# A change to a kernel

A Trainium2 kernel in Tile. Each change is traced through the code before it is run; then its result is given, and at the end why.

## The inputs

From the reference program:

~~~python
D_MODEL = 1024
BATCH = 1
SEQ = 256
DEPTH = 2
MEM_LEN = 256
HEAD_DIM = 64
LRU_WIDTH = 256
LRU_BLOCKS = 4
LRU_BLOCK = LRU_WIDTH // LRU_BLOCKS
CONV_WIDTH = 4
LRU_C = 8.0
FOX_HEADS = 8
FOX_WIDTH = FOX_HEADS * HEAD_DIM
RET_HEADS = 4
RET_WIDTH = RET_HEADS * HEAD_DIM
MIX_WIDTH = LRU_WIDTH + FOX_WIDTH + RET_WIDTH
SPLIT_SIZES = (LRU_WIDTH, LRU_WIDTH, FOX_WIDTH, FOX_WIDTH, FOX_WIDTH, FOX_HEADS, RET_WIDTH, RET_WIDTH, RET_WIDTH, RET_WIDTH)
IN_WIDTH = sum(SPLIT_SIZES)
CROSS_HEADS = 4
CROSS_HEAD_DIM = D_MODEL // CROSS_HEADS
D_FF = ((8 * D_MODEL + 3 * 256 - 1) // (3 * 256)) * 256
Q_BLOCK = 128
RET_CHUNK = 128
ROPE_THETA = 10000.0
EPS = 1e-6
NSA_HEADS = 8
NSA_KV_HEADS = 2
CMP_LEN = 32
CMP_STRIDE = 16
CMP_HIDDEN = 256
SLC_LEN = 64
SLC_TOPN = 16
NSA_WINDOW = 512
FORCE_SCORE = 1e4
SB_HEADS = 4
SWA_HEADS = 4
SWA_KV_HEADS = 2
SWA_WINDOW = 128
NUM_BUCKETS = 32
MAX_DISTANCE = 128
N_BIAS_HEADS = NSA_HEADS + SWA_HEADS
D_FF_2 = 2816
NORM_EPS = 1e-6
def setup_inputs(seed=0):
    out = dict(first_inputs(seed))
    for name, value in second_inputs(seed + 1).items():
        if name != "x":
            out[name + "_2"] = value
    return out
def setup_inputs(seed=0):
    import zlib
    import numpy as np
    out = dict(_drawn_inputs(seed))
    spreads = {}
    factors = {'post_mix_g': 2.709,
     'b_rg': 8.0,
     'b_ig': 8.0,
     'pre_cross_g': 3.152,
     'post_cross_g': 2.76,
     'pre_ffn_g': 2.673,
     'post_ffn_g': 3.909,
     'ffn1_norm_2': 8.0,
     'mix_norm_2': 8.0,
     'nsa_q_norm_2': 8.0,
     'nsa_k_norm_2': 8.0,
     'nsa_cmp_k_w1_2': 2.901,
     'nsa_cmp_k_w2_2': 2.865,
     'swa_q_norm_2': 8.0,
     'swa_k_norm_2': 8.0,
     'swa_sinks_2': 42.338,
     'ffn2_norm_2': 8.0}
    for name, (base, spread) in spreads.items():
        noise = np.random.default_rng([zlib.crc32(name.encode()), seed]).standard_normal(out[name].shape)
        drawn = base * np.exp(spread * noise) if base else spread * noise
        out[name] = __import__('jax').numpy.asarray(drawn.astype(out[name].dtype))
    for name, factor in factors.items():
        out[name] = (out[name] * factor).astype(out[name].dtype)
    return out
~~~

## The kernel

This version passes the check below. Parts that the changes do not touch are left out, as marked.

~~~python
import math
from contextlib import ExitStack
import concourse.bass as bass
import concourse.tile as tile
from concourse import mybir
from concourse._compat import with_exitstack
F32 = mybir.dt.float32
F32R = mybir.dt.float32r
BF16 = mybir.dt.bfloat16
I32 = mybir.dt.int32
AF = mybir.ActivationFunctionType
ALU = mybir.AluOpType
AX = mybir.AxisListType
PSUM = bass.MemoryType.PSUM
DRAM = bass.MemoryType.DRAM
DEPTH, D, S, P = 2, 1024, 256, 128
FF = 2816
EPS = 1e-6
NEG = -1e30
NPIECE = 6
# ... lines 21 to 37 left out
class Weights:
    def __init__(self, nc, ctx, tc):
        self.nc = nc
        self.raw_pool = ctx.enter_context(tc.tile_pool(name="w_raw", bufs=NRAW))
# ... lines 42 to 47 stand in the diff
            a = min(a_chunk, k1 - k)
            ci = len(self.chunks)
            self.chunks.append((ap[k * P : (k + a) * P, c0:c1].rearrange("(a p) n -> p a n", p=P), a, b))
            for j in range(0, a, a_piece):
                n = min(a_piece, a - j)
                self.pieces.append([ci, j, n, b, split, j + n >= a, None, list(range(k + j, k + j + n))])
    def start(self, n):
        self.raw = {}
        for _ in range(n):
# ... lines 57 to 66 left out
    def _make_upto(self, n):
        nc = self.nc
        n = min(n, len(self.pieces))
        while self.made < n:
            p = self.pieces[self.made]
            ci, j, a, b, split, last = p[:6]
            if ci >= self.loaded:
                return
            raw = self.raw[ci][:, j : j + a, :]
            if split:
                hi = self.pool.tile([P, PIECE], F32R, tag="hi", name=f"whi{self.made}")
                lo = self.pool.tile([P, PIECE], F32R, tag="lo", name=f"wlo{self.made}")
                flat = raw.rearrange("p a n -> p (a n)")
                nc.scalar.copy(hi[:, : a * b], flat)
                nc.vector.tensor_sub(lo[:, : a * b], flat, hi[:, : a * b].bitcast(F32))
                p[6] = (hi[:, : a * b].rearrange("p (a n) -> p a n", a=a), lo[:, : a * b].rearrange("p (a n) -> p a n", a=a))
                if last:
                    self.made += 1
                    del self.raw[ci]
                    self._load()
                    continue
            else:
                p[6] = (raw, None)
            self.made += 1
    def take(self):
        i = self.taken
        self.taken += 1
# ... lines 94 to 99 stand in the diff
        p = self.pieces[i]
        if not p[4] and p[5]:
# ... lines 102 to 108 stand in the diff
    def dump(name, ap):
        if dbg and name in dbg:
            nc.sync.dma_start(dbg[name], ap)
    ctx.enter_context(tc.manual_schedule())
    count = [0]
    def nm(s):
        count[0] += 1
        return f"{s}_{count[0]}"
    cpool = ctx.enter_context(tc.tile_pool(name="const", bufs=1))
    W = Weights(nc, ctx, tc)
    tpool = ctx.enter_context(tc.tile_pool(name="tpool", bufs=2))
    gpool = ctx.enter_context(tc.tile_pool(name="gpool", bufs=2))
# ... lines 121 to 134 stand in the diff
        hi = tpool.tile([P, 8, S], F32R, tag="thi", name=nm("thi"))
        lo = tpool.tile([P, 8, S], F32R, tag="tlo", name=nm("tlo"))
        return Split(hi, lo)
    def put(dst_hi, dst_lo, src, engine=None):
        nc.scalar.copy(dst_hi, src)
        nc.vector.tensor_sub(dst_lo, src, dst_hi.bitcast(F32))
    sides = []
    def side(gen):
        sides.append(gen)
    def pump(n=3):
        moved = False
        for g in list(sides[:n]):
            try:
                next(g)
            except StopIteration:
                sides.remove(g)
            moved = True
        return moved
    def need(T, kt, t):
        while (kt, t) not in T.ready:
# ... lines 155 to 159 left out
        nc.tensor.matmul(ps, xhi, whi, start=start, stop=False)
        nc.tensor.matmul(ps, xhi, wlo, start=False, stop=False)
        nc.tensor.matmul(ps, xlo, whi, start=False, stop=stop)
    def mm_nat(dst, T, t, piece, first, last):
        hi, lo, kts, _ = piece
# ... lines 165 to 172 left out
    def nat_blocks(T, blocks, skew=0):
        seq = []
        for n, mk, cb in blocks:
            seq += [(i, n, mk, cb, {}) if i == 0 else (i, n, mk, cb, None) for i in range(n)]
        state = {}
        cur = None
        items = []
        for i, n, mk, cb, st in seq:
            if st is not None:
                cur = {"dst": None, "mk": mk}
            items.append((i, n, cb, cur))
        def run(item, piece, t):
            i, n, cb, st = item
            if st["dst"] is None:
                st["dst"] = st["mk"]()
            mm_nat(st["dst"][0], T, t, piece, i == 0, i == n - 1)
            if t == 1 and i == n - 1 and cb:
                cb(st["dst"][1])
        held = []
        for k in range(min(skew, len(items))):
            piece = W.take()
            if k == skew - 1:
                need(T, 7, 1)
            run(items[k], piece, 0)
            held.append(piece)
        for k, piece in enumerate(held):
            run(items[k], piece, 1)
            W.done(piece[3])
            pump()
        for k in range(len(held), len(items)):
            piece = W.take()
            run(items[k], piece, 0)
            run(items[k], piece, 1)
            W.done(piece[3])
            pump()
# ... lines 208 to 210 left out
    def stat_block(T, npieces, ncb, cb, dst=None):
        a = dst if dst is not None else acc()
        for i in range(npieces):
            piece = W.take()
            hi, lo, kts, idx = piece
            for j, kt in enumerate(kts):
                need(T, kt, 0)
                need(T, kt, 1)
                for c in range(ncb):
                    ps = a[:, c * S : (c + 1) * S]
                    cs = slice(c * P, (c + 1) * P)
                    first, last = i == 0 and j == 0, i == npieces - 1 and j == len(kts) - 1
# ... lines 223 to 228 left out
    def out_rows(kt_of, npieces, tail, chain, early=False):
        accs = (acc(), acc())
        dst = lambda t, c, e: accs[t][:, c:e]
        held = []
        for i in range(npieces):
            hi, lo, kts, idx = W.take()
            T, base = kt_of(kts[0])
            piece = (hi, lo, [k - base for k in kts], idx)
            if i < npieces - tail:
                for t in (0, 1):
                    mm_nat(dst, T, t, piece, i == 0, False)
                W.done(idx)
                pump()
            else:
                mm_nat(dst, T, 0, piece, i == 0, i == npieces - 1)
# ... lines 244 to 274 stand in the diff
            if not early:
# ... lines 276 to 281 stand in the diff
        t = pool.tile([P, hi_ - lo_], F32, tag=f"c_{name}", name=nm(name), bufs=1)
        nc.sync.dma_start(t, cst[:, lo_:hi_])
        return t
    ident = const(cpool, "ident")
# ... lines 286 to 289 left out
    def bcast_row(pool, row, n, tag, bufs=None):
# ... lines 291 to 305 left out
        ps = aux()
# ... lines 307 to 314 left out
        def __init__(self, g_row, T=None):
# ... lines 316 to 358 left out
        for c0, c1 in FBLOCKS:
# ... lines 360 to 362 left out
    def ffn(T, chain_maker, n_fill):
        with tc.tile_pool(name=nm("ffn"), bufs=2) as fp:
# ... lines 365 to 367 left out
            hold = {}
            def gate_done(a):
# ... lines 370 to 395 left out
            for c0, c1 in FBLOCKS:
                n = c1 - c0
                np_ = 4 if n == 512 else 2
# ... lines 399 to 405 stand in the diff
        w = I["w_in"][l]
        for c0 in (1536, 2568):
            W.plan(w, c0, c0 + 512, 0, 8, 4, 2)
        W.plan(w, 2048, 2056, 0, 8, 8, 8)
        for c0 in (1024, 512, 0, 2056):
# ... lines 411 to 432 left out
    def mixer1(l, T, cos, sin, next_maker):
        with tc.tile_pool(name=nm("mix1"), bufs=2) as mp:
            one = lambda shape, tag, dt=F32: mp.tile(shape, dt, tag=tag, name=nm(tag), bufs=1)
# ... lines 436 to 493 left out
                    sc = mp.tile([P, 384], F32, tag="sc", name=nm("sc"))
# ... lines 495 to 610 left out
            def ret():
# ... lines 612 to 614 left out
                ry = one([P, 2, S], "thr")
                for t in (0, 1):
                    ps = aux()
                    for c in range(4):
# ... lines 619 to 625 stand in the diff
                    if i < 3:
                        decays.append(load_decay(i + 1))
                    if i >= 1:
                        h = i - 1
                        pv(ob.rearrange("p (t n) -> p t n", t=2)[:, :, h * 64 : h * 64 + 64], st.pop(h), rvg[:, :, h * 64 : h * 64 + 64])
                    if i < 4:
                        b, r = i // 2, (i % 2) * 64
                        rs = slice(r, r + 64)
# ... lines 634 to 685 left out
        ps = aux()
# ... lines 687 to 691 left out
    def pv(dst, w, v):
        nc.tensor.matmul(dst[:, 0, :], w[0], v[:, 0, :], start=True, stop=True)
        nc.tensor.matmul(dst[:, 1, :], w[1], v[:, 0, :], start=True, stop=False)
        nc.tensor.matmul(dst[:, 1, :], w[2], v[:, 1, :], start=False, stop=True)
    def plan_cross(l):
        plan_fill(units["cross", l])
        for c0 in range(0, D, 256):
# ... lines 699 to 751 left out
    def cross(l, T, next_maker):
        with tc.tile_pool(name=nm("cross"), bufs=2) as mp:
            def load_kv(h):
                out_ = []
                for kind in ("k", "v"):
                    t = mp.tile([P, 2, S], F32, tag=f"m{kind}", name=nm(f"m{kind}"))
                    nc.sync.dma_start(t.rearrange("p b n -> p (b n)"), kvd[l, kind][h])
# ... lines 759 to 764 stand in the diff
                if h < 3:
                    kv[h + 1] = load_kv(h + 1)
                ps = aux()
# ... lines 768 to 770 left out
                ngm, sums = sm(2, "ngm"), sm(2, "csum")
                nc.vector.tensor_reduce(ngm, ps.rearrange("p (t k) -> p t k", t=2), axis=AX.X, op=ALU.max, negate=True)
                pr = mp.tile([P, 2, S], F32, tag="cpr", name=nm("cpr"))
# ... lines 774 to 780 left out
                ps = aux()
                for t in (0, 1):
                    for c in (0, 1):
                        nc.tensor.transpose(ps[:, c * S + t * P : c * S + (t + 1) * P], pr[:, t, c * P : (c + 1) * P], ident)
# ... lines 785 to 791 stand in the diff
                ov = ob.rearrange("p (d q) -> p d q", d=2)
                put(O.hi[:, 2 * h : 2 * h + 2, :], O.lo[:, 2 * h : 2 * h + 2, :], ov)
                for kt in (2 * h, 2 * h + 1):
                    O.ready.add((kt, 0))
                    O.ready.add((kt, 1))
            def q_done(h):
                def f(a):
                    qT = mp.tile([P, 2, S], F32, tag="cqT", name=nm("cqT"))
                    nc.scalar.activation(qT.rearrange("p c q -> p (c q)"), a[:, :512], AF.Copy, scale=1.0 / 16)
                    side(head(h, qT))
                return f
# ... lines 803 to 809 stand in the diff
        pi_ = cpool.tile([P, 2], I32, tag="pos_i", name="pos_i")
        pf = cpool.tile([P, 2], F32, tag="pos_f", name="pos_f")
        nc.sync.dma_start(pi_, I["positions"][0].rearrange("(t p) -> p t", p=P))
        fr = const(cpool, "freq")
# ... lines 814 to 816 left out
        for dst, shift in ((sin, 0.0), (cos, 0.25)):
# ... lines 818 to 824 left out
            c1 = 6.28125
            c2 = float(int((TWO_PI - c1) * 2 ** 20)) / 2 ** 20
            for c in (c1, c2, TWO_PI - c1 - c2):
                nc.vector.scalar_tensor_tensor(a, n, -c, a, op0=ALU.mult, op1=ALU.add)
            if shift:
                nc.vector.tensor_scalar(a, a, TWO_PI * shift, None, op0=ALU.add)
# ... lines 831 to 895 stand in the diff
            wv = one([P, 2, P], "wv")
            vsw = one([P, 2, 2, P], "vsw")
            qT = one([P, 4, S], "qT")
            kT = one([P, 2, S], "kT")
            wqT = one([P, 2, S], "wqT")
            wkT = one([P, S], "wkT")
            gate = one([P, 2, 24], "gate")
# ... lines 903 to 906 left out
            nsnk = one([P, 4], "nsnk")
            nc.vector.tensor_scalar(nsnk, snk, -1.0, None, op0=ALU.mult)
            gd = lambda t_: t_.rearrange("p (a d) -> p a d", d=64)
            halves = lambda a: a.rearrange("p (t n) -> p t n", t=2)
            def load_bias(h):
# ... lines 912 to 919 stand in the diff
                return sc
            def scores(q, k, rs):
                ps = aux()
# ... lines 923 to 933 stand in the diff
            def svwq_done(a):
                v = halves(a)
                nc.scalar.copy(sv, v[:, :, :S])
                hold["wqk"] = w = t4()
                for t in (0, 1):
                    nc.scalar.copy(w[:, t * 384 : t * 384 + S].rearrange("p (r g d) -> p g r d", r=2, g=2),
                                   v[:, t, S:].rearrange("p (g r d) -> p g r d", g=2, r=2))
            def wkv_done(a):
                v = halves(a)
# ... lines 943 to 950 stand in the diff
                s12, r12 = sm(12, "s12"), sm(12, "r12")
                yield
                nc.vector.tensor_reduce(s12, gd(sq), axis=AX.X, op=ALU.add)
                rsqrt_eps(r12, s12, 1.0 / 64)
                nc.vector.tensor_tensor(gd(sq), gd(w), r12.unsqueeze(2).to_broadcast([P, 12, 64]), op=ALU.mult)
# ... lines 956 to 964 left out
                ngm, sums = mp.tile([P, 8], F32, tag="wng", name=nm("wng")), mp.tile([P, 8], F32, tag="wsm", name=nm("wsm"))
                bias = [load_bias(8)]
                st = {}
                for i in range(4 + 3):
# ... lines 969 to 985 stand in the diff
                                        snk.unsqueeze(2).to_broadcast([P, 4, 2]), op=ALU.add)
# ... lines 987 to 993 stand in the diff
                for t in (0, 1):
                    to_T(Y, halves(y)[:, t, :], t, 6, 2)
            def sqk_done(a):
# ... lines 997 to 1003 stand in the diff
                st = {}
                for i in range(4 + 3):
# ... lines 1006 to 1012 stand in the diff
                        z, s = st.pop(i - 2)
                        ps = aux()
# ... lines 1015 to 1019 left out
                        st["w", i - 2] = z
                    if i < 4:
                        b, rs = i // 2, slice((i % 2) * 64, (i % 2) * 64 + 64)
# ... lines 1023 to 1029 stand in the diff
                        nc.scalar.activation(s, z, AF.Abs)
                        nc.scalar.activation(s, s, AF.Exp, scale=-1.0)
                        nc.scalar.activation(s, s, AF.Ln, bias=1.0)
# ... lines 1033 to 1039 stand in the diff
            def nq_done(a):
                n = t4()
                nc.scalar.activation(n, a, AF.Square)
                s16, r16 = sm(16, "s16"), sm(16, "r16")
                nc.vector.tensor_reduce(s16, gd(n), axis=AX.X, op=ALU.add)
# ... lines 1045 to 1056 left out
            def nkv_done(a):
# ... lines 1058 to 1064 left out
                nc.vector.tensor_copy(vsw[:, 0], v[:, :, 384:])
            def nwin_done(a):
                v = halves(a)
                kk = hold["kk"]
                nc.vector.tensor_copy(kk[:, :, 1, :], v[:, :, :P])
# ... lines 1070 to 1075 stand in the diff
                yield
                pos = pcol(l, 20, 16)
                for k in (0, 1):
                    ps = aux()
                    for g in (0, 1):
                        for t in (0, 1):
                            nc.tensor.transpose(ps[:, g * S + t * P : g * S + (t + 1) * P], halves(d)[:, t, (2 * k + g) * P : (2 * k + g + 1) * P], ident)
                    for g in (0, 1):
                        for u in (0, 1):
                            rs = slice(u * 64, u * 64 + 64)
                            base = ps[rs, g * S + u : g * S + S]
                            win = bass.AP(tensor=base.tensor, offset=base.offset, ap=[list(base.ap[0]), [2, 16], [16, 15]])
                            nc.vector.tensor_tensor(blocks[rs, k, :, g * 15 : g * 15 + 15], win, pos[rs].unsqueeze(2).to_broadcast([64, 16, 15]), op=ALU.add)
                    yield
                hold["blocks_ready"] = True
            def compress_mm():
                while "blocks_ready" not in hold:
                    assert pump()
                for k in (0, 1):
                    ps = aux()
                    for i in (0, 1):
                        raw, _, kts, idx = W.take()
# ... lines 1098 to 1101 left out
                        W.done(idx)
                    hh, th = mp.tile([P, 2, 30], F32, tag="hh", name=nm("hh")), mp.tile([P, 2, 30], F32, tag="hth", name=nm("hth"))
                    v = ps[:, :60].rearrange("p (b m) -> p b m", b=2)
                    nc.scalar.activation(hh, v, AF.Copy, scale=0.5)
# ... lines 1106 to 1112 stand in the diff
                sq = t2()
                nc.scalar.activation(sq, kv, AF.Square)
                nc.vector.tensor_scalar(gate, gate, 0.5, 0.5, op0=ALU.mult, op1=ALU.add)
                yield
                s8, r8 = sm(8, "s8"), sm(8, "r8")
                nc.vector.tensor_reduce(s8, gd(sq), axis=AX.X, op=ALU.add)
                rsqrt_eps(r8, s8, 1.0 / 64)
                nc.vector.tensor_tensor(gd(kv), gd(kv), r8.unsqueeze(2).to_broadcast([P, 8, 64]), op=ALU.mult)
                yield
                ps = aux()
                for b in (0, 1):
                    for t in (0, 1):
# ... lines 1125 to 1171 stand in the diff
                    nc.tensor.matmul(ps[:, t * S : (t + 1) * S], pcT[:, t * P : (t + 1) * P], vbd[:, g * S : (g + 1) * S], start=True, stop=True)
                nc.vector.tensor_tensor(y, ps, y, op=ALU.add)
                yield
                for t in (0, 1):
# ... lines 1176 to 1183 stand in the diff
                kbd, vmask, valid = const(mp, "kbd"), const(mp, "vbd"), const(mp, "cvalid")
                bc = one([P, S], "bc")[:, :240]
                nc.sync.dma_start(bc, bcmp)
                hk, tk = hold["hid", 0]
                hv, tv = hold["hid", 1]
# ... lines 1189 to 1243 left out
                pcT = hold["pcT"] = one([P, S], "bc")
                nc.scalar.copy(pcT, ps[:, :S])
                yield
            th = []
            def gate_done(a):
# ... lines 1249 to 1260 stand in the diff
                dst = lambda t, c, e: accs[t][:, c:e]
                held = [W.take() for _ in range(n)]
                for t in (0, 1):
                    for i, (hi, lo, kts, idx) in enumerate(held):
                        mm_nat(dst, Y, t, (hi, lo, [kt0 + k for k in kts], idx), i == 0, i == n - 1)
                        if t == 1:
                            W.done(idx)
                            pump()
                    m = merged[t]
                    for c in (0, 1):
                        cs = slice(c * 512, (c + 1) * 512)
                        gt = halves(th[g0 + c])[:, t, :]
                        if first:
                            nc.vector.scalar_tensor_tensor(m[:, cs], gt, 1.0, accs[t][:, cs], op0=ALU.add, op1=ALU.mult)
                        else:
# ... lines 1276 to 1282 stand in the diff
            up(0, 4, 4, False)
            def merged_T(t):
                to_T(M, merged[t], t, 0, 4)
                yield
                to_T(M, merged[t][:, 512:], t, 4, 4)
# ... lines 1288 to 1294 stand in the diff
        return chain.next
    stop = upto if upto is not None else 10 ** 9
    units = {("mixer1", 0): 5, ("cross", 0): 3, ("ffn", 0): 1, ("next", 0): 1, ("mixer1", 1): 3, ("cross", 1): 3, ("ffn", 1): 0, ("next", 1): 0}
# ... lines 1298 to 1327 left out
    for _ in range(NRAW - 1):
# ... lines 1329 to 1339 left out
    if phases[0][0] == "mixer1":
        mem["pool"] = block1.enter_context(tc.tile_pool(name="mem", bufs=1))
# ... lines 1342 to 1348 stand in the diff
        elif ph == "cross":
            cur = cross(l, cur.T, maker(i))
        elif ph == "ffn":
# ... lines 1352 to 1360 stand in the diff
                cur = ffn(cur.T, maker(i), 0)
# ... lines 1362 to 1401 left out
    c32 = np.zeros((32, 863), np.float32)
    c32[bucket(rev), np.arange(383)] = 1.0
    c32[bucket(fwd), 383 + np.arange(480)] = 1.0
    um = np.zeros((12, 383), np.float32)
# ... lines 1406 to 1429 left out
    data = {name: _np.ascontiguousarray(inputs[name]) for name in _INS}
# ... lines 1431 to 1440 left out
~~~

## The check

Each version is built for the chip and then run in the instruction-level simulator with its race detector on. The run must end, and the outputs must be finite and agree with the reference within bounds. A version can fail by a data race, a semaphore race, a deadlock, NaN or inf, wrong values, a read of memory that it has not written, or a refusal by the build. The simulator fills memory that was never written with NaN and refuses most reads of bytes that still belong to an earlier tile. Tile gives a tile its slot at its first write; tiles of one tag take their slots in the order in which the code first writes them, while other ready work may be reordered; a deadlock over slots is found when the kernel is built. The race detector takes semaphore waits and drains, with what follows from them, as order. Queue order serves between TensorE's matmuls and transposes, except in the row-tile case below; on another engine it does not order a compute instruction's write after an earlier compute instruction's read, whatever the distance. It also counts as data races, when nothing orders them, two engines on one PSUM bank and 32-partition quadrant, reads included; two matmuls from different row tiles of one tiling mode into one bank and quadrant; and two Pool instructions in which different Q7 cores both read or both write the same 16 partitions, the cores being counted from each operand's start partition. A wait on an engine's compute instruction covers its earlier compute instructions. Most reads of SBUF or PSUM bytes last written under another tensor's name are refused, padding included.

## Change 1, to the kernel above

~~~diff
--- before.py
+++ after.py
@@ -42,6 +42,7 @@
         self.pool = ctx.enter_context(tc.tile_pool(name="w_split", bufs=NPIECE))
         self.chunks, self.pieces = [], []
         self.loaded = self.made = self.taken = self.done_n = 0
+        self.limit = None
     def plan(self, ap, c0, c1, k0, k1, a_chunk, a_piece, split=True):
         b = c1 - c0
         for k in range(k0, k1, a_chunk):
@@ -94,6 +95,12 @@
         self._make_upto(i + 1)
         assert self.made > i, "a piece is asked for before its buffers are free"
         return self.pieces[i][6] + (self.pieces[i][7], i)
+    def refill(self):
+        n = self.done_n + NPIECE - 1
+        self._make_upto(n if self.limit is None else min(n, self.limit))
+    def allow(self, n):
+        self.limit = None if n is None else self.made + n
+        self.refill()
     def done(self, i):
         assert i == self.done_n
         self.done_n += 1
@@ -102,7 +109,7 @@
             del self.raw[p[0]]
             self._load()
         p[6] = None
-        self._make_upto(self.done_n + NPIECE - 1)
+        self.refill()
 @with_exitstack
 def tile_two_blocks(ctx, tc, I, out, upto=None, dbg=None, start=0):
     nc = tc.nc
@@ -121,14 +128,14 @@
     small = ctx.enter_context(tc.tile_pool(name="small", bufs=4))
     ps_acc = ctx.enter_context(tc.tile_pool(name="ps_acc", bufs=2, space=PSUM))
     ps_aux = ctx.enter_context(tc.tile_pool(name="ps_aux", bufs=2, space=PSUM))
-    ps_o = ctx.enter_context(tc.tile_pool(name="ps_o", bufs=2, space=PSUM))
+    ps_o = ctx.enter_context(tc.tile_pool(name="ps_o", bufs=1, space=PSUM))
     dpool = ctx.enter_context(tc.tile_pool(name="dram", bufs=1, space=DRAM))
     def acc():
         return ps_acc.tile([P, 1024], F32, tag="acc", name=nm("acc"))
     def aux():
         return ps_aux.tile([P, 512], F32, tag="aux", name=nm("aux"))
-    def obank():
-        return ps_o.tile([P, 512], F32, tag="o", name=nm("o"))
+    def obank(tag="o0"):
+        return ps_o.tile([P, 512], F32, tag=tag, name=nm("o"))
     def sm(n, tag="sm"):
         return small.tile([P, n], F32, tag=f"{tag}{n}", name=nm(tag))
     def split_T():
@@ -244,31 +251,39 @@
                 held.append((T, piece, i))
         steps = chain.pre(0, accs[0])
         for T, piece, i in held:
-            next(steps, None)
+            W.allow(0)
+            more = next(steps, 0) is None
             if early and i == npieces - 1:
-                run_all(steps)
                 run_all(chain.tr(0))
             mm_nat(dst, T, 1, piece, i == 0, i == npieces - 1)
             W.done(piece[3])
-        run_all(steps)
+            if more:
+                W.allow(1)
         return accs[1]
     def run_all(gen):
         for _ in gen:
             pass
     def into_next(chain, y1, n, both, early=False):
         steps = chain.pre(1, y1)
+        W.allow(0)
+        next(steps, None)
+        W.allow(1)
         if both:
             for i, _ in enumerate(fill_steps(n)):
-                if i == 2:
+                if i == 1:
                     run_all(chain.tr(0))
+                W.allow(0)
                 next(steps, None)
+                W.allow(1 if i < 2 else None)
                 if i == 2 * n - 2:
                     run_all(chain.tr(1))
         elif n:
             for i, _ in enumerate(fill_steps(n)):
                 if i == 0:
                     run_all(chain.tr(0))
+                W.allow(0)
                 next(steps, None)
+                W.allow(1)
             run_all(steps)
             side(chain.tr(1))
         else:
@@ -276,6 +291,7 @@
                 run_all(chain.tr(0))
             run_all(steps)
             side(chain.tr(1))
+        W.allow(None)
     cst, c32d, prmd = I["c128"], I["c32"], I["prm"]
     def const(pool, name, dt=F32, tag=None):
         lo_, hi_ = C128[name]
@@ -399,7 +415,7 @@
                 blocks += [(np_, set_n(n), gate_done), (np_, dst_tiles, up_done(c0, n))]
             nat_blocks(T, blocks, skew=4)
             chain = chain_maker()
-            y1 = out_rows(lambda k: (A, 0), FF // P, 6, chain, not n_fill)
+            y1 = out_rows(lambda k: (A, 0), FF // P, 5, chain, not n_fill)
             into_next(chain, y1, n_fill, False, not n_fill)
         return chain.next
     def plan_mixer1(l):
@@ -619,7 +635,7 @@
                         nc.tensor.transpose(ps[:, c * P : (c + 1) * P], rot[:, t, c * P : (c + 1) * P], ident)
                     nc.scalar.copy(rqkT[:, :, t * P : (t + 1) * P], ps.rearrange("p (c q) -> p c q", c=4))
                     yield
-                ob = obank()
+                ob = obank("o1")
                 st = {}
                 decays = [load_decay(0)]
                 for i in range(4 + 1):
@@ -759,6 +775,8 @@
                     out_.append(t)
                 return out_
             kv = {0: load_kv(0)}
+            bias = (bias_rows, bias_squares)[l](mp)
+            side(bias)
             O = split_T()
             def head(h, qT):
                 kT, v = kv.pop(h)
@@ -785,7 +803,7 @@
                 pt = mp.tile([P, 2, S], F32, tag="cpt", name=nm("cpt"))
                 nc.scalar.copy(pt.rearrange("p c q -> p (c q)"), ps)
                 yield
-                ob = obank()
+                ob = obank(f"o{h % 2}")
                 for d in (0, 1):
                     for c in (0, 1):
                         nc.tensor.matmul(ob[:, d * S : (d + 1) * S], v[:, c, d * P : (d + 1) * P], pt[:, c, :], start=c == 0, stop=c == 1)
@@ -803,7 +821,9 @@
             for h in range(4):
                 stat_block(T, 2, 2, q_done(h))
             chain = next_maker()
-            y1 = out_rows(lambda k: (O, 0), 8, 6, chain)
+            while bias in sides:
+                pump()
+            y1 = out_rows(lambda k: (O, 0), 8, 5, chain)
             into_next(chain, y1, units["ffn", l], False)
         return chain.next
     def rotary_tables():
@@ -831,65 +851,78 @@
             nc.vector.tensor_scalar(a, a, math.pi, -math.pi, op0=ALU.min, op1=ALU.max)
             yield
             nc.scalar.activation(dst.rearrange("p t f -> p (t f)"), a, AF.Sin)
-    def bias_tables():
-        tiles = dpool.tile([12, P, S], F32, tag="btiles", name="btiles")
-        cmp_ = dpool.tile([P, 240], F32, tag="bcmp", name="bcmp")
-        ud = dpool.tile([12, 384], F32, tag="ud", name="ud")
-        with tc.tile_pool(name="bias", bufs=1) as bp:
-            c32 = bp.tile([32, 863], F32, name="c32s")
-            rb = bp.tile([32, 12], F32, name="rb")
-            um = bp.tile([12, 383], F32, name="um")
-            u = bp.tile([12, 384], F32, name="u")
-            for t, s_ in ((c32, c32d), (rb, I["rel_bias_2"]), (um, I["umask"])):
-                nc.sync.dma_start(t, s_)
-            anti, cmask = const(bp, "anti"), const(bp, "cmask")
+    btiles = dpool.tile([12, P, S], F32, tag="btiles", name="btiles")
+    bcmp = dpool.tile([P, 240], F32, tag="bcmp", name="bcmp")
+    ud = dpool.tile([12, 384], F32, tag="ud", name="ud")
+    def bias_rows(bp):
+        one = lambda shape, tag: bp.tile(shape, F32, tag=tag, name=nm(tag), bufs=1)
+        c32, rb, um, u = one([32, 863], "c32"), one([32, 12], "rb"), one([12, 383], "um"), one([12, 384], "u")
+        for t, s_ in ((c32, c32d), (rb, I["rel_bias_2"]), (um, I["umask"])):
+            nc.sync.dma_start(t, s_)
+        cmask = const(bp, "cmask")
+        nc.gpsimd.memset(u[:, 383:], 0.0)
+        for _ in range(3):
+            yield
+        ps = aux()
+        nc.tensor.matmul(ps[:12, :383], rb, c32[:, :383], start=True, stop=True)
+        nc.vector.tensor_tensor(u[:, :383], ps[:12, :383], um, op=ALU.add)
+        nc.sync.dma_start(ud, u)
+        yield
+        ps = aux()
+        for t in (0, 1):
+            for n in range(15):
+                off = 383 + 255 + t * P - 31 - 16 * n
+                o = (t * 15 + n) * 8
+                nc.tensor.matmul(ps[:, o : o + 8], c32[:, off : off + P], rb[:, :8], start=True, stop=True)
+        bc = one([P, 2, 4, 2, 15], "bc")
+        for t in (0, 1):
+            nc.vector.tensor_tensor(bc[:, t], ps[:, t * 120 : (t + 1) * 120].rearrange("p (n g r) -> p r g n", g=2, r=4),
+                                    cmask[:, t * 15 : (t + 1) * 15].unsqueeze(1).unsqueeze(1).to_broadcast([P, 4, 2, 15]), op=ALU.add)
+        nc.sync.dma_start(bcmp, bc.rearrange("p t r g n -> p (t r g n)"))
+    def bias_squares(bp):
+        anti = const(bp, "anti")
+        hks = []
+        def load(h):
+            hk = bp.tile([P, 2, S], F32, tag="hk", name=nm("hk"))
+            nc.sync.dma_start(hk, bass.AP(tensor=ud.tensor, offset=ud.offset + h * 384, ap=[[1, P], [384, 2], [1, S]]))
+            hks.append(hk)
+        load(0)
+        for h in range(0, 12, 2):
+            if h + 2 < 12:
+                load(h + 2)
+            yield
             ps = aux()
-            nc.tensor.matmul(ps[:12, :383], rb, c32[:, :383], start=True, stop=True)
-            nc.gpsimd.memset(u[:, 383:], 0.0)
-            nc.vector.tensor_tensor(u[:, :383], ps[:12, :383], um, op=ALU.add)
-            nc.sync.dma_start(ud, u)
-            ps = aux()
-            for t in (0, 1):
-                for n in range(15):
-                    off = 383 + 255 + t * P - 31 - 16 * n
-                    o = (t * 15 + n) * 8
-                    nc.tensor.matmul(ps[:, o : o + 8], c32[:, off : off + P], rb[:, :8], start=True, stop=True)
-            bc = bp.tile([P, 2, 4, 2, 15], F32, name="bc")
-            for t in (0, 1):
-                nc.vector.tensor_tensor(bc[:, t], ps[:, t * 120 : (t + 1) * 120].rearrange("p (n g r) -> p r g n", g=2, r=4),
-                                        cmask[:, t * 15 : (t + 1) * 15].unsqueeze(1).unsqueeze(1).to_broadcast([P, 4, 2, 15]), op=ALU.add)
-            nc.sync.dma_start(cmp_, bc.rearrange("p t r g n -> p (t r g n)"))
-            hk = bp.tile([P, 12, S], F32, name="hk")
-            nc.sync.dma_start(hk, bass.AP(tensor=ud.tensor, offset=ud.offset, ap=[[1, P], [384, 12], [1, S]]))
-            for h in range(0, 12, 2):
-                ps = aux()
-                nc.tensor.matmul(ps, anti, hk[:, h : h + 2, :].rearrange("p h k -> p (h k)"), start=True, stop=True)
-                bt = bp.tile([P, 2, S], F32, tag="bt", name=nm("bt"), bufs=2)
-                nc.vector.tensor_copy(bt.rearrange("p h k -> p (h k)"), ps)
-                nc.sync.dma_start(tiles[h : h + 2].rearrange("h p k -> p h k"), bt)
-        return tiles, cmp_
+            nc.tensor.matmul(ps, anti, hks.pop(0).rearrange("p h k -> p (h k)"), start=True, stop=True)
+            bt = bp.tile([P, 2, S], F32, tag="bts", name=nm("bts"))
+            nc.scalar.copy(bt.rearrange("p h k -> p (h k)"), ps)
+            nc.sync.dma_start(btiles[h : h + 2].rearrange("h p k -> p h k"), bt)
     def plan_mixer2(l):
         w = I["w_in_2"][l]
-        W.plan(w, 1816, 2328, 0, 8, 4, 2)
-        W.plan(w, 2328, 2584, 0, 8, 8, 4)
-        for c0 in (1304, 0, 512):
-            W.plan(w, c0, c0 + 512, 0, 8, 4, 2)
-        W.plan(w, 1024, 1304, 0, 8, 4, 2)
-        for n, k, br in (("sb", 2, 1), ("swa", 2, 2), ("nsa", 4, 0)):
-            for c0 in (0, 512):
-                c1 = 2584 + br * D + c0
-                W.plan(w, c1, c1 + 512, 0, 8, 4, 2)
-                if n == "sb" and c0 == 0:
-                    for kv in ("k", "v"):
-                        W.plan(I[f"nsa_cmp_{kv}_w1_2"][l], 0, 256, 0, 16, 8, 8, split=False)
-            W.plan(I[f"w_up_{n}_2"][l], 0, D, 0, k, 2, 1)
+        nat = lambda c0, n: W.plan(w, c0, c0 + n, 0, 8, 4 if n > 256 else 8, 2 if n > 256 else 4)
+        up = lambda n, k: W.plan(I[f"w_up_{n}_2"][l], 0, D, 0, k, 2, 1)
+        gates = lambda b: [nat(2584 + b * D + c, 512) for c in (0, 512)]
+        nat(0, 512)
+        nat(512, 512)
+        nat(1024, 280)
+        nat(1304, 512)
+        for kv in ("k", "v"):
+            W.plan(I[f"nsa_cmp_{kv}_w1_2"][l], 0, 256, 0, 16, 8, 8, split=False)
+        nat(1816, 512)
+        nat(2328, 256)
+        gates(1)
+        gates(2)
+        up("sb", 2)
+        up("swa", 2)
+        gates(0)
+        up("nsa", 4)
         W.plan(I["w_out_2"][l], 0, D, 0, 8, 2, 1)
     def mixer2(l, T, next_maker):
         with tc.tile_pool(name=nm("mix2"), bufs=2) as mp:
             one = lambda shape, tag, dt=F32: mp.tile(shape, dt, tag=tag, name=nm(tag), bufs=1)
-            t4 = lambda: mp.tile([P, 1024], F32, tag="t4", name=nm("t4"), bufs=4)
+            t4 = lambda: mp.tile([P, 1024], F32, tag="t4", name=nm("t4"), bufs=6)
             t2 = lambda: mp.tile([P, 512], F32, tag="t2", name=nm("t2"), bufs=2)
-            r3 = lambda: mp.tile([P, 384], F32, tag="r3", name=nm("r3"), bufs=5)
+            r3 = {"n": lambda: mp.tile([P, 384], F32, tag="rn", name=nm("rn"), bufs=5),
+                  "s": lambda: mp.tile([P, 384], F32, tag="rs", name=nm("rs"), bufs=6)}
             Y = split_T()
             qn, kn, swq, swk = (pcol(l, 16 + i) for i in range(4))
             sv = one([P, 2, S], "sv")
@@ -912,8 +945,8 @@
                 t = mp.tile([P, S], F32, tag="bt", name=nm("bt"))
                 nc.sync.dma_start(t, btiles[h])
                 return t
-            def probs(ps, bias, sum_, ngm, first=1e38):
-                sc = r3()
+            def probs(ring, ps, bias, sum_, ngm, first=1e38):
+                sc = r3[ring]()
                 for t, (c0, c1, b) in enumerate(((0, P, bias[:, P:]), (P, 384, bias))):
                     nc.vector.tensor_tensor_reduce(sc[:, c0:c1], ps[:, c0:c1], b, -1.0, first, ALU.add, ALU.min, ngm[:, t : t + 1])
                     nc.scalar.activation(sc[:, c0:c1], sc[:, c0:c1], AF.Exp, bias=ngm[:, t : t + 1], scale=-1.0, accum_out=sum_[:, t : t + 1])
@@ -923,11 +956,11 @@
                 nc.tensor.matmul(ps[:, :P], q[rs, :P], k[rs, :P], start=True, stop=True)
                 nc.tensor.matmul(ps[:, P:384], q[rs, P:], k[rs, :], start=True, stop=True)
                 return ps
-            def turned(pr):
+            def turned(ring, pr):
                 ps = aux()
                 for c in range(3):
                     nc.tensor.transpose(ps[:, c * P : (c + 1) * P], pr[:, c * P : (c + 1) * P], ident)
-                w = r3()
+                w = r3[ring]()
                 nc.scalar.copy(w, ps[:, :384])
                 return w[:, :P], w[:, P : 2 * P], w[:, 2 * P :]
             hold = {}
@@ -943,8 +976,10 @@
                 w = hold["wqk"]
                 nc.vector.tensor_copy(w[:, :768].rearrange("p (t n) -> p t n", t=2)[:, :, S:], v[:, :, :P])
                 nc.vector.tensor_copy(wv, v[:, :, P:S])
-                side(swa())
+                hold["wqk_ready"] = True
             def swa():
+                while "wqk_ready" not in hold:
+                    yield
                 w = hold["wqk"][:, :768]
                 sq = t4()[:, :768]
                 nc.scalar.activation(sq, w, AF.Square)
@@ -969,17 +1004,17 @@
                     if i >= 3:
                         h = i - 3
                         if h == 0:
-                            ob = obank()
+                            ob = obank("o1")
                         g = h // 2
                         pv(halves(ob)[:, :, h * 64 : (h + 1) * 64], st.pop(("T", h)), wv[:, :, g * 64 : (g + 1) * 64])
                     if 0 <= i - 2 < 4:
-                        st["T", i - 2] = turned(st.pop(i - 2))
+                        st["T", i - 2] = turned("s", st.pop(i - 2))
                     if i < 4:
                         if i < 3:
                             bias.append(load_bias(9 + i))
                         g, r = i // 2, i % 2
                         ps = scores(wqT[:, r, :], wkT, slice(g * 64, g * 64 + 64))
-                        st[i] = probs(ps, bias.pop(0), sums[:, 2 * i : 2 * i + 2], ngm[:, 2 * i : 2 * i + 2], nsnk[:, i : i + 1])
+                        st[i] = probs("s", ps, bias.pop(0), sums[:, 2 * i : 2 * i + 2], ngm[:, 2 * i : 2 * i + 2], nsnk[:, i : i + 1])
                     yield
                 e8 = sm(8, "e8")
                 nc.vector.tensor_tensor(e8.rearrange("p (h t) -> p h t", t=2), ngm.rearrange("p (h t) -> p h t", t=2),
@@ -987,7 +1022,7 @@
                 nc.scalar.activation(e8, e8, AF.Exp)
                 nc.vector.tensor_add(e8, e8, sums)
                 nc.vector.reciprocal(e8, e8)
-                y = t2()
+                y = one([P, 512], "ys")
                 for t in (0, 1):
                     nc.vector.tensor_tensor(gd(halves(y)[:, t]), gd(halves(ob)[:, t]), e8.rearrange("p (h t) -> p h t", t=2)[:, :, t : t + 1].to_broadcast([P, 4, 64]), op=ALU.mult)
                 yield
@@ -997,7 +1032,10 @@
                 hold["sqk"] = w = t4()
                 nc.scalar.activation(w[:, :512], a[:, :512], AF.Copy, scale=0.125)
                 nc.vector.tensor_copy(w[:, 512:], a[:, 512:])
-                side(sb())
+                side(both())
+            def both():
+                yield from sb()
+                yield from swa()
             def sb():
                 w = hold["sqk"].rearrange("p (c q) -> p c q", c=4)
                 yield
@@ -1006,7 +1044,9 @@
                     if i >= 3:
                         h = i - 3
                         if h == 0:
-                            ob = obank()
+                            while "wqk" not in hold:
+                                yield
+                            ob = obank("o1")
                         wt = st.pop(("w", h))
                         pv(halves(ob)[:, :, h * 64 : (h + 1) * 64], (wt[:, :P], wt[:, P : 2 * P], wt[:, 2 * P :]), sv[:, :, h * 64 : (h + 1) * 64])
                     if 0 <= i - 2 < 4:
@@ -1023,7 +1063,7 @@
                         ps = aux()
                         nc.tensor.matmul(ps[:, :S], w[rs, 2 + b, :P], w[rs, b, :], start=True, stop=True)
                         nc.tensor.matmul(ps[:, S:384], w[rs, 2 + b, P:], w[rs, b, P:], start=True, stop=True)
-                        z, s = r3(), r3()
+                        z, s = r3["s"](), r3["s"]()
                         nc.scalar.copy(z[:, P:S], ps[:, P:S])
                         for c in (0, S):
                             nc.vector.tensor_tensor(z[:, c : c + P], ps[:, c : c + P], strict, op=ALU.add)
@@ -1033,7 +1073,7 @@
                         nc.vector.scalar_tensor_tensor(s, z, 0.0, s, op0=ALU.max, op1=ALU.add)
                         st[i] = (z, s)
                     yield
-                y = t2()
+                y = one([P, 512], "ys")
                 nc.scalar.copy(y, ob)
                 for t in (0, 1):
                     to_T(Y, halves(y)[:, t, :], t, 4, 2)
@@ -1070,6 +1110,7 @@
                 nc.scalar.copy(vsw[:, 1], v[:, :, P:S])
                 nc.scalar.activation(gate, v[:, :, S : S + 24], AF.Tanh, scale=0.5)
                 side(nsa())
+                side(compress_blocks())
             def compress_blocks():
                 d = hold["dup"]
                 blocks = hold["blocks"] = t4()[:, :960].rearrange("p (k j m) -> p k j m", k=2, j=16)
@@ -1106,7 +1147,7 @@
                     nc.scalar.activation(th, hh, AF.Tanh)
                     hold["hid", k] = (hh, th)
                     pump()
-                hold["hid_ready"] = True
+                side(compress_attention())
             def nsa():
                 kk = hold["kk"]
                 kv = kk.rearrange("p t b n -> p (t b n)")
@@ -1125,47 +1166,44 @@
                         nc.tensor.transpose(ps[:, b * S + t * P : b * S + (t + 1) * P], kk[:, t, b, :], ident)
                 nc.vector.tensor_scalar(kT, halves(ps), kn, None, op0=ALU.mult)
                 yield
-                yield from compress_blocks()
                 sums = mp.tile([P, 2, 2, 8], F32, tag="nsm", name=nm("nsm"), bufs=1)
-                units = [(g, r, b) for g in (0, 1) for r in range(4) for b in (0, 1)]
-                bias = {0: load_bias(0)}
-                st, obs = {}, {}
+                units = [(g, b, r) for g in (0, 1) for b in (0, 1) for r in range(4)]
                 n = len(units)
+                bias = [load_bias(0)]
+                st = {}
                 for i in range(n + 3):
                     if i >= 3:
-                        g, r, b = units[i - 3]
+                        g, b, r = units[i - 3]
                         if r == 0:
-                            obs[b] = obank()
-                        pv(halves(obs[b])[:, :, r * 64 : (r + 1) * 64], st.pop(("T", i - 3)), vsw[:, b, :, g * 64 : (g + 1) * 64])
-                        if r == 3 and b == 1:
-                            if g == 0:
-                                yield from compress_attention()
-                            yield from group_out(g, obs, sums)
+                            ob = obank("o0")
+                        pv(halves(ob)[:, :, r * 64 : (r + 1) * 64], st.pop(("T", i - 3)), vsw[:, b, :, g * 64 : (g + 1) * 64])
+                        if r == 3:
+                            branch_out(g, b, ob, sums)
                     if 0 <= i - 2 < n:
-                        st["T", i - 2] = turned(st.pop(i - 2))
+                        st["T", i - 2] = turned("n", st.pop(i - 2))
                     if i < n:
-                        g, r, b = units[i]
-                        h = g * 4 + r
-                        if b == 0 and h + 1 < 8:
-                            bias[h + 1] = load_bias(h + 1)
+                        g, b, r = units[i]
+                        if i + 1 < n:
+                            bias.append(load_bias(units[i + 1][0] * 4 + units[i + 1][2]))
                         ps = scores(qT[:, r, :], kT[:, b, :], slice(g * 64, g * 64 + 64))
-                        st[i] = probs(ps, bias[h], sums[:, b, :, h], sm(2, "ngm"))
-                        if b == 1:
-                            del bias[h]
+                        st[i] = probs("n", ps, bias.pop(0), sums[:, b, :, g * 4 + r], sm(2, "ngm"))
                     yield
-            def group_out(g, obs, sums):
-                c = mp.tile([P, 2, 2, 4], F32, tag="co", name=nm("co"))
-                nc.vector.reciprocal(c, sums[:, :, :, 4 * g : 4 * g + 4])
-                for b in (0, 1):
-                    nc.vector.tensor_tensor(c[:, b], c[:, b], gate[:, :, 8 * (b + 1) + 4 * g : 8 * (b + 1) + 4 * g + 4], op=ALU.mult)
-                ys = []
-                for b in (0, 1):
-                    y = t2()
-                    nc.vector.tensor_tensor(gd(y), gd(obs[b]), c[:, b].rearrange("p t r -> p (t r)").unsqueeze(2).to_broadcast([P, 8, 64]), op=ALU.mult)
-                    ys.append(y)
-                y = ys[0]
-                nc.gpsimd.tensor_tensor(y, y, ys[1], op=ALU.add)
-                yield
+                    if i >= 3 and units[i - 3][1:] == (1, 3):
+                        while "pcT" not in hold:
+                            yield
+                        yield from group_out(units[i - 3][0])
+            def branch_out(g, b, ob, sums):
+                c = mp.tile([P, 2, 4], F32, tag="co", name=nm("co"))
+                nc.vector.reciprocal(c, sums[:, b, :, 4 * g : 4 * g + 4])
+                nc.vector.tensor_tensor(c, c, gate[:, :, 8 * (b + 1) + 4 * g : 8 * (b + 1) + 4 * g + 4], op=ALU.mult)
+                y = t2()
+                nc.vector.tensor_tensor(gd(y), gd(ob), c.rearrange("p t r -> p (t r)").unsqueeze(2).to_broadcast([P, 8, 64]), op=ALU.mult)
+                if b == 0:
+                    hold["y"] = y
+                else:
+                    nc.gpsimd.tensor_tensor(hold["y"], hold["y"], y, op=ALU.add)
+            def group_out(g):
+                y = hold["y"]
                 ps = aux()
                 pcT, vbd = hold["pcT"], hold["vbd"]
                 for t in (0, 1):
@@ -1176,8 +1214,6 @@
                     to_T(Y, halves(y)[:, t, :], t, 2 * g, 2)
                     yield
             def compress_attention():
-                while "hid_ready" not in hold:
-                    yield
                 w2 = [one([P, 2, 64], f"w2{k}") for k in (0, 1)]
                 for k, n in ((0, "k"), (1, "v")):
                     nc.sync.dma_start(w2[k], I[f"nsa_cmp_{n}_w2_2"][l].rearrange("(b p) d -> p b d", p=P))
@@ -1249,12 +1285,10 @@
                 w = t4()
                 nc.scalar.activation(w, a, AF.Tanh, scale=0.5)
                 th.append(w)
-            nat_blocks(T, [(4, dst_tiles, svwq_done), (2, dst_tiles, wkv_done)], skew=4)
+            nat_blocks(T, [(4, dst_tiles, nq_done), (4, dst_tiles, nkv_done), (4, dst_tiles, nwin_done)], skew=4)
             stat_block(T, 4, 4, sqk_done)
-            nat_blocks(T, [(4, dst_tiles, nq_done), (4, dst_tiles, nkv_done), (4, dst_tiles, nwin_done)])
-            nat_blocks(T, [(4, dst_tiles, gate_done)])
             compress_mm()
-            nat_blocks(T, [(4, dst_tiles, gate_done)])
+            nat_blocks(T, [(4, dst_tiles, svwq_done), (2, dst_tiles, wkv_done)] + [(4, dst_tiles, gate_done)] * 4)
             merged = [gpool.tile([P, D], F32, tag="h", name=nm("merged")) for _ in (0, 1)]
             def up(kt0, n, g0, first):
                 accs = (acc(), acc())
@@ -1276,7 +1310,6 @@
                             nc.vector.scalar_tensor_tensor(gt, gt, 1.0, accs[t][:, cs], op0=ALU.add, op1=ALU.mult)
                             nc.vector.tensor_add(m[:, cs], m[:, cs], gt)
             up(4, 2, 0, True)
-            nat_blocks(T, [(4, dst_tiles, gate_done)] * 2)
             up(6, 2, 2, False)
             nat_blocks(T, [(4, dst_tiles, gate_done)] * 2)
             M = split_T()
@@ -1288,7 +1321,7 @@
             for t in (0, 1):
                 side(merged_T(t))
             chain = next_maker()
-            y1 = out_rows(lambda k: (M, 0), 8, 6, chain, True)
+            y1 = out_rows(lambda k: (M, 0), 8, 5, chain, True)
             into_next(chain, y1, 0, False, True)
             dump("Y", Y.hi.bitcast(F32))
             dump("M2", merged[0])
@@ -1342,7 +1375,6 @@
         mem["T"] = Split(mem["pool"].tile([P, 8, S], F32R, tag="mhi", name="mhi"), mem["pool"].tile([P, 8, S], F32R, tag="mlo", name="mlo"))
         side(rotary_tables())
         side(memory_norm())
-    tables = []
     for i, (ph, l) in enumerate(phases):
         if ph == "mixer1":
             cur = mixer1(l, cur.T, cos, sin, maker(i)).next
@@ -1352,9 +1384,6 @@
             cur = ffn(cur.T, maker(i), units["next", l])
         else:
             block1.close()
-            if not tables:
-                tables += bias_tables()
-                btiles, bcmp = tables
             if ph == "mixer2":
                 cur = mixer2(l, cur.T, maker(i))
             else:
~~~

### Trace

1. Hunks in order.
- `Weights`: `limit`, `refill`, `allow`; `done` calls `refill`. Touches when `hi`/`lo` tiles (6 slots each) are made.
- `ps_o` goes to `bufs=1` with tags `o0`, `o1`.
- `out_rows`, `into_next`: `W.allow` around `next(steps)`; `run_all(steps)` removed twice; `chain.tr(0)` at `i == 1`; tail 6 becomes 5.
- `ret` uses `o1`; `cross` uses `o{h % 2}` and starts a `bias` side.
- `bias_tables` splits into `bias_rows` (l=0) and `bias_squares` (l=1); DRAM `btiles`, `bcmp`, `ud`.
- `plan_mixer2` reordered; `t4` 4 to 6 slots; `r3` becomes `rn` (5) and `rs` (6); new `ys`.
- `both()` runs `sb` then `swa`, each on `o1`; `nsa` on `o0` with `branch_out`; `compress_blocks`, `compress_attention` become sides.

2. PSUM. `acc` 2×2 banks, `aux` 2, `o0` 1, `o1` 1: 8 banks, as before.

3. Plan against takes. `nat(0,512)`, `nat(512,512)`, `nat(1024,280)`: 4 pieces each (280 > 256), for `nq_done`, `nkv_done`, `nwin_done`. `nat(1304,512)` gives 4 for `stat_block(T, 4, 4, ...)`. The two w1 plans give 2 pieces each; `compress_mm` takes 2×2. Then 4 (`svwq`), 2 (`wkv`), gates(1), gates(2) = 16 = four blocks, `sb` 2, `swa` 2, gates(0) 8, `nsa` 4. `th[0:2]` is branch 1 for `up(4, 2, 0)`, `th[2:4]` branch 2 for `up(6, 2, 2)`, `th[4:6]` branch 0. Order and columns agree.

4. `W.allow`. Can a limit starve `take`? `take` calls `_make_upto(i + 1)` directly, without `limit`. `refill` never exceeds `done_n + 5`, and a tail of 5 holds 5 pieces against 6 slots. `into_next` ends with `W.allow(None)`.

5. Are `pre` steps finished before `tr`? In `out_rows`, 5 held pieces give 5 `next` calls; with `early`, `tr(0)` follows the fifth. In the `both` branch no `run_all(steps)` precedes `tr(1)`: steps advance 1 + (2n−1) times by `i == 2n−2`, 6 for n=3; the old code gave 5 with the same absence. The yield count of `pre` is in lines left out.

6. Bias sides. `ud` is written in cross 0 by `dma_start(ud, u)`, with column 383 from the memset, and read in cross 1. The window reads up to h·384 + 127 + 384 + 255; for h=10 that is 4606 < 4608. `while bias in sides: pump()` finishes each generator inside its pool. `hk` has 2 slots: load(0), load(2), then matmul 0, then load(4) waits on matmul 0, which is traced earlier. The `bts` store on the sync queue waits on the ScalarE copy, which needs only hk0. `aux()` tiles here are written and read without a yield between. The SBUF added to the cross pool is about 13 KiB; its total cannot be formed.

7. Pump calendar of mixer2, counted from `nwin_done` as pump 1. `stat_block` pumps are in left-out lines; one per piece gives pumps 2–5. `compress_blocks` needs 4 `next` calls, so `blocks_ready` is set by pump 4. `sqk_done` adds `both` near pump 5; `compress_mm` gives pumps 6, 7, then adds `compress_attention`. `svwq` pumps 8–11, with `svwq_done` just before 11; `wkv_done` before 13; gate blocks call `gate_done` before 17, 21, 25, 29. At most three sides are live, so `sides[:3]` skips none.

8. `sv` before its read. `sb` i=0..2 falls on pumps 7–9 and reaches `while "wqk" not in hold` at pump 10. `svwq_done` copies `sv` and then sets `hold["wqk"]`, so the first `pv` is traced after the write. `swa` waits for `wqk_ready`, set after `wv` is copied.

9. Ring `rs` in `sb`. Allocations z0 s0 z1 s1 on i=0,1. At i=2 the middle stage uses (z0, s0), keeps z0, then z2 s2 make six. At i=3 `pv` frees z0 and the middle stage frees s1; s0 is already free; z3 s3 fit. `swa` holds at most p0..p2 and two `turned` results, under 6. Ring `rn` in `nsa` per trip: `pv` frees T(i−3), `turned` takes T(i−2) and frees p(i−2), `probs` takes p(i): at most 4 live of 5.

10. Bank `o1`. `sb` ends with `nc.scalar.copy(y, ob)` before `swa` asks for `obank("o1")` at its i=3; the single `ys` slot is read by `to_T` in `sb` before `swa` writes it. In `cross`, head h+2 reuses the bank after `put` of head h, traced directly behind its matmuls.

11. Bank `o0`. Within a group each `pv` starts with `start=True`; the t=1 pair is adjacent, so no open group is cleared. `branch_out` reads `ob` at r=3 (i=6, 10, 14, 18) before the next `obank("o0")` at i=7, 11, 15.

12. Ring `t2` (2 slots). Does `kk` hold one? It is created in left-out lines; `nsa`'s `sq` is freed before the loop, and `kk` last read by the transposes. y(0,0) at i=6, y(0,1) at i=10, freed by the GpSimd add; `group_out(0)` runs right after i=10 and frees `hold["y"]` before i=14. Whether `compress_attention` takes `t2` is not printed. The GpSimd add has SBUF operands only, all 128 partitions.

13. Ring `bt` (2 slots), now shared by `nsa` and `swa` at the same time. `nsa` per trip loads bias(i+1), then `probs` reads bias(i), so it holds one tile across each yield. `swa` holds one as well: `load_bias(8)` before its loop. If both overlap, `nsa`'s `load_bias` needs a third slot before its own `probs` frees one. Is that a cycle? With N_i and S_j live, the DMA of N_{i+1} waits for a slot; `probs` on N_i is traced next and needs only `scores` and N_i, not that DMA, so it runs and frees N_i. The DMA proceeds. Then `swa` loads S_{j+1}, waits, and `probs` on S_j frees a slot. Behind the blocked DMA on the sync queue are weight loads, which these `probs` do not need. Timing: `nsa` loop starts at pump 4, i=10 at 14, loads end at about pump 21; `sb` ends near 15 and `swa` loops from about 19, so the overlap is short and only stalls, provided a freed slot is taken from the pool as Tile does.

14. Ring `t4` (6 slots). `nq`'s n and `dup` are free by pump 4; `blocks` by 7; `sqk` after `sb` i=3 (pump 11). `wqk` (11) lives until `swa`'s `tensor_tensor` reads `gd(w)`, and `sq` (about 16) until `swa`'s transposes near 18. th0 at 17, th1 21, th2 25, th3 29: four live. `up(4, ...)` uses th0, th1 and `up(6, ...)` th2, th3 before th4, th5. Peak under 6.

15. SBUF in mix2: `t4` +8192, rings 11×1536 against 5×1536 = +9216, `ys` +2048, `co` −64: 19392 bytes more per partition. `block1.close()` precedes it; the total cannot be formed from the printed lines.

16. Readers of Y: `mm_nat` and `to_T` readiness are left out; `pcT` is awaited by `while "pcT" not in hold`, and `compress_attention` is pumped independently from pump 8.

17. Weighing. No printed line shows a fault. Open items are the 19 KiB of SBUF growth, the yield count of `pre`, and slot cycles. The riskiest new access is the overlapped `load_bias` on two `bt` slots, closed by `probs(..., bias.pop(0), ...)` needing only the earlier tile. The forecast is a pass.

Verdict before the run: it passes the check (chance of passing: 62 in 100).

### Result

The version passed the check.

## Why change 1 passed

A near version read memory that it had not written, or went out of bounds:

~~~text
RuntimeError: Attempt to read data for sbuf tensor sv_767_9159 (id: 1345) accessed memory that's potentially conflicting with
  - ahi_709_7801 (line 381, id: 1153)
~~~

From that version to this one:

~~~diff
--- before.py
+++ after.py
@@ -1045,4 +1045,6 @@
                         h = i - 3
                         if h == 0:
+                            while "wqk" not in hold:
+                                yield
                             ob = obank("o1")
                         wt = st.pop(("w", h))
~~~

The exposed place is the first read of `sv` in `sb`. The reordered plan starts `both()` from `sqk_done`, while `sv` gets its only printed write later, in `nc.scalar.copy(sv, v[:, :, :S])` inside `svwq_done`, after `compress_mm()` and four more pieces. `sb` advances one step per `pump()`, so nothing in the call order holds its `pv(..., sv[:, :, h * 64 : (h + 1) * 64])` behind that copy.

The deciding rule comes from the code and the check: dependencies follow traced order, so a read traced before a tile's first write has no write to wait on, and most such reads are refused, the `pv` read of `sv` among them. `while "wqk" not in hold: yield` keeps the order, because `svwq_done` sets `hold["wqk"]` only after the copy into `sv`.

The near version lacks exactly those two lines. Its message names a read of `sv_767_9159` over bytes belonging to `ahi_709_7801`, an earlier tile; the only printed reader of `sv` is the `pv` call in `sb`, first reached at `h == 0`. Before the change, `svwq_done` ran in the first `nat_blocks` call, ahead of `stat_block(T, 4, 4, sqk_done)`, and that order protected the same `pv`. On a chip the unguarded read would likely take stale bytes (not run); the simulator pass settles nothing about the chip.

The trace in hindsight. Step 8 decided it: `sb` reaches i=3 about one pump before `svwq_done`, and the `"wqk"` wait closes that gap, as the near version confirms. Step 9's "at most 4 live of 5" holds as a bound: with T(i−3) freed, p(i−2), p(i−1) and T(i−2) make 3, and p(i) comes after p(i−2) is freed, so the peak is 3. Step 6 is false in "about 13 KiB": each `cross` call opens its own pool, `bias_rows` adds about 7.5 KiB per partition at l=0, and `bias_squares` about 8.5 KiB at l=1 (`hk` and `bts` 2×2048 bytes each, plus `anti`). Steps 7, 13 and 14, and the pump numbers of step 8, rested on a guessed pump count for `stat_block`; steps 5, 12 and 16 on left-out lines. The pass settles the 19392 bytes of SBUF growth, the `pre` step count and the slot cycles. Step 17 ranked `bt` as riskiest; the near run points to `sv`.

To carry over. When a change reorders the blocks whose callbacks fill tiles for pumped side generators, check for each tile a generator reads that its writer is traced first, by call order or by a flag set after the write.
